# A change to a kernel

A Trainium2 kernel in Tile for eight cores. Each change is traced through the code before it is run; then its result is given, and at the end why.

## The inputs

From the reference program:

~~~python
D_MODEL = 1024
BATCH = 1
SEQ = 256
DEPTH = 2
GRID_W = 64
CTX_LEN = 256
N_HEADS = 16
N_KV_HEADS = 4
HEAD_DIM = 64
GROUP = N_HEADS // N_KV_HEADS
ROPE_THETA = 10000.0
ROPE_PAIRS_PER_AXIS = HEAD_DIM // 4
Q_BLOCK = 128
D_CONV = D_MODEL
CONV_K = 31
CONV_PAD = (CONV_K - 1) // 2
D_FF = 2816
N_EXPERTS = 8
TOP_K = 2
D_EXPERT = 3584
MOE_BLOCK = 128
N_BRANCHES = 2
N_MOD = 6
EPS = 1e-6
Q_W = N_HEADS * HEAD_DIM
KV_W = N_KV_HEADS * HEAD_DIM
OFF_K = Q_W
OFF_V = OFF_K + KV_W
OFF_CONV = OFF_V + KV_W
OFF_GATE = OFF_CONV + 2 * D_CONV
IN_W = OFF_GATE + N_BRANCHES * D_MODEL
N_DENSE = (DEPTH + 1) // 2
N_MOE = DEPTH // 2
kernel_name = "hybrid_gqa_conformer_moe_dit"
_drawn_inputs = setup_float32
def setup_float32(seed: int = 0) -> dict:
    key = jax.random.key(0)
    ks = iter(jax.random.split(key, 40))
    def nrm(shape, scale):
        return jax.random.normal(next(ks), shape, jnp.float32) * scale
    def gain(shape):
        return 1.0 + nrm(shape, 0.02)
    D = D_MODEL
    return {
        "x": nrm((BATCH, SEQ, D), 1.0),
        "c": nrm((BATCH, D), 1.0),
        "ctx": nrm((BATCH, CTX_LEN, D), 1.0),
        "c_ctx": nrm((D,), 1.0),
        "w_ada": nrm((DEPTH, D, N_MOD * D), D ** -0.5),
        "b_ada": nrm((DEPTH, N_MOD * D), 0.02),
        "g_mix": gain((DEPTH, D)),
        "g_ffn": gain((DEPTH, D)),
        "w_in": nrm((DEPTH, D, IN_W), D ** -0.5),
        "q_norm": gain((DEPTH, HEAD_DIM)),
        "k_norm": gain((DEPTH, HEAD_DIM)),
        "w_attn_o": nrm((DEPTH, Q_W, D), Q_W ** -0.5),
        "conv_dw": nrm((DEPTH, CONV_K, D_CONV), CONV_K ** -0.5),
        "conv_b": nrm((DEPTH, D_CONV), 0.02),
        "conv_ln_g": gain((DEPTH, D_CONV)),
        "conv_ln_b": nrm((DEPTH, D_CONV), 0.02),
        "w_conv_o": nrm((DEPTH, D_CONV, D), D_CONV ** -0.5),
        "w_out": nrm((DEPTH, D, D), D ** -0.5),
        "w_ff_gate": nrm((N_DENSE, D, D_FF), D ** -0.5),
        "w_ff_up": nrm((N_DENSE, D, D_FF), D ** -0.5),
        "w_ff_down": nrm((N_DENSE, D_FF, D), D_FF ** -0.5),
        "w_router": nrm((N_MOE, D, N_EXPERTS), D ** -0.5),
        "b_router": nrm((N_MOE, N_EXPERTS), 0.01),
        "w_moe_gate": nrm((N_MOE, N_EXPERTS, D, D_EXPERT), D ** -0.5),
        "w_moe_up": nrm((N_MOE, N_EXPERTS, D, D_EXPERT), D ** -0.5),
        "w_moe_down": nrm((N_MOE, N_EXPERTS, D_EXPERT, D), D_EXPERT ** -0.5),
        "g_final": gain((D,)),
    }
def setup_float32(seed=0):
    import zlib
    import numpy as np
    out = dict(_drawn_inputs(seed))
    spreads = {}
    factors = {'q_norm': 8.0,
     'k_norm': 8.0,
     'conv_b': 6.684,
     'conv_ln_g': 2.709,
     'conv_ln_b': 3.606,
     'g_final': 7.786,
     'b_router': 3.212}
    for name, (base, spread) in spreads.items():
        noise = np.random.default_rng([zlib.crc32(name.encode()), seed]).standard_normal(out[name].shape)
        drawn = base * np.exp(spread * noise) if base else spread * noise
        out[name] = __import__('jax').numpy.asarray(drawn.astype(out[name].dtype))
    for name, factor in factors.items():
        out[name] = (out[name] * factor).astype(out[name].dtype)
    return out
def setup_inputs():
    return {k: jnp.asarray(v).astype(jnp.bfloat16) for k, v in setup_float32(0).items()}
~~~

## The kernel

This version passes the check below. Parts that the changes do not touch are left out, as marked.

~~~python
import numpy as np
import ml_dtypes
import concourse.bass as bass
import concourse.tile as tile
from concourse import mybir
F32 = mybir.dt.float32
F16 = mybir.dt.float16
B16 = mybir.dt.bfloat16
I32 = mybir.dt.int32
A = mybir.ActivationFunctionType
OP = mybir.AluOpType
AX = mybir.AxisListType
ENG = mybir.EngineType
ALL8 = ("core_a", "core_b", "hbm")
EPS = 1e-6
BIG = 11264
def input_shard_spec():
    return {
# ... lines 19 to 27 left out
        "w_ff_gate": (None, None, ALL8),
        "w_ff_up": (None, None, ALL8),
        "w_ff_down": (None, ALL8, None),
        "w_router": (None, ALL8, None),
        "w_moe_gate": (None, None, None, ALL8),
        "w_moe_up": (None, None, None, ALL8),
        "w_moe_down": (None, None, ALL8, None),
# ... lines 35 to 61 left out
def kernel(tc, ins, outs):
    nc = tc.nc
    V, S, T, G = nc.vector, nc.scalar, nc.tensor, nc.gpsimd
    pid = nc.partition_id()
    kvh = pid // 2
    grp = [list(range(8))]
    WAIT = mybir.DependencyInfo(mybir.DependencyClass.Sync, mybir.DependencyReason.SCHED_ONLY)
    with (
        tc.sbuf_pool(name="cst", bufs=1) as cp,
        tc.sbuf_pool(name="ex", bufs=1) as ep,
        tc.sbuf_pool(name="big", bufs=6) as bp,
        tc.sbuf_pool(name="act", bufs=1) as ap,
    ):
        pctx = tc.psum_pool(name="ps", bufs=1)
        pcur = [pctx.__enter__(), 6]
        def mmt(shape=(128, 512), name="mm"):
            return pcur[0].tile(list(shape), F32, name=name, tag="mm", bufs=pcur[1])
        def smt(shape, name="sm"):
            return pcur[0].tile(list(shape), F32, name=name, tag="sm", bufs=2)
        gate = {"after": None}
        def wdma(out, in_):
            d = nc.sync.dma_start(out=out, in_=in_)
# ... lines 84 to 89 stand in the diff
        s0 = s0ctx.__enter__()
        tf_np, tb_np, io_np = _tables()
        bA, bB, bC, bF, bM0, bM1 = [big(n) for n in ("bA", "bB", "bC", "bF", "M0", "M1")]
        crow = cp.tile([16, 128], B16, name="crow")
        xf = s0.tile([128, 4, 1024], B16, name="xf")
        xo = s0.tile([128, 4, 128], B16, name="xo")
        tb = cp.tile([128, tb_np.shape[1]], B16, name="tb")
        nc.sync.dma_start(out=xf[:, 0:2, :], in_=ins["x"][0].rearrange("(i p) f -> p i f", p=128))
        nc.scalar.dma_start(out=crow[0:8, :], in_=ins["c"][0, :].rearrange("(k f) -> k f", f=128))
        nc.scalar.dma_start(out=crow[8:16, :], in_=ins["c_ctx"][:].rearrange("(k f) -> k f", f=128))
        nc.scalar.dma_start(out=tb[:], in_=nc.inline_tensor(tb_np, name="tb_c")[:, :])
        nc.sync.dma_start(out=xf[:, 2:4, :], in_=ins["ctx"][0].rearrange("(i p) f -> p i f", p=128))
        adc = bC[:, 0:2048].rearrange("p (k j f) -> p k j f", k=8, j=2)
        wad = ins["w_ada"][0].rearrange("(k p) (j f) -> p k j f", p=128, f=1024)
        for j in (1, 0):
            nc.sync.dma_start(out=adc[:, :, j, :], in_=wad[:, :, j, bass.ds(pid * 128, 128)])
        nc.scalar.dma_start(out=xo[:, 0:2, :], in_=ins["x"][0][:, bass.ds(pid * 128, 128)].rearrange("(i p) f -> p i f", p=128))
        nc.scalar.dma_start(out=xo[:, 2:4, :], in_=ins["ctx"][0][:, bass.ds(pid * 128, 128)].rearrange("(i p) f -> p i f", p=128))
        WIN = ((0, 1536, 128), (128, 2560, 128), (256, 0, 128), (448, 1024, 64), (512, 1280, 64), (576, 3584, 128), (704, 4608, 128))
        def load_win(l, b, parts):
            t = b[:, 0:6656].rearrange("p (k f) -> p k f", k=8)
# ... lines 111 to 124 stand in the diff
            nc.scalar.dma_start(out=rows[16 + 6 * l:22 + 6 * l, :],
                                in_=ins["b_ada"][l].rearrange("(j f) -> j f", f=1024)[:, bass.ds(pid * 128, 128)])
        for nm, r in (("g_mix", 28), ("g_ffn", 30), ("conv_b", 32), ("conv_ln_g", 34), ("conv_ln_b", 36)):
            nc.gpsimd.dma_start(out=rows[r:r + 2, :], in_=ins[nm][:, :])
        for nm, r in (("q_norm", 39), ("k_norm", 41)):
            for hh in range(2):
                nc.gpsimd.dma_start(out=rows[r:r + 2, hh * 64:hh * 64 + 64], in_=ins[nm][:, :])
        nc.scalar.dma_start(out=rows[43:105, :], in_=ins["conv_dw"].rearrange("l k f -> (l k) f"))
        tf = cp.tile([128, tf_np.shape[1]], F32, name="tf")
# ... lines 134 to 138 left out
        hs16 = cp.tile([128, 2], F16, name="hs16")
        V.tensor_copy(hs16[:], tb[:, 640:642])
        id16 = cp.tile([128, 128], F16, name="id16")
        V.tensor_copy(id16[:], idb)
        one16 = cp.tile([128, 1], F16, name="one16")
        V.memset(one16[:], 1.0)
        oneb = cp.tile([128, 1], B16, name="oneb")
        V.memset(oneb[:], 1.0)
        epst = cp.tile([128, 2], F32, name="epst")
        V.memset(epst[:, 0:1], EPS)
# ... lines 149 to 154 stand in the diff
        c_ps = smt([128, 16])
        T.matmul(c_ps[:], crow[:], tb[0:16, 0:16], start=True, stop=True)
        cth = cp.tile([128, 16], F32, name="cth")
        S.activation(cth[:], c_ps[:], A.Tanh, scale=0.5)
        V.tensor_scalar(cth[:], cth[:], 0.5, 0.5, OP.mult, OP.add)
        V.tensor_tensor(cth[:], cth[:], c_ps[:], OP.mult)
        cs = cp.tile([128, 8, 4], F16, name="cs")
        ctv = cth[:].rearrange("p (v k) -> p k v", v=2)
        V.tensor_copy(cs[:, :, 0:2], ctv)
        V.tensor_tensor(cs[:, :, 2:4], ctv, cs[:, :, 0:2], OP.subtract)
        def warm(n):
            w = smt([128, 512], name="warm")
            for _ in range(n):
                T.matmul(w[:], idb, tb[:, 0:512], start=True, stop=True)
        def colls(bufs, n):
            return tc.collective(replica_groups=grp, shared_outs=[b[:] for b in bufs], sems=n)
        def ag(cc, sem, dst, src):
            inc = cc.remote_dma_broadcast_einops(dst, src, remote_sem=sem, repeat="R p f -> S p R f")
            cc.wait_inc(sem, inc, acquire=[dst])
        def a2a(cc, sem, dst, src):
            inc = cc.remote_dma_broadcast_einops(dst, src, remote_sem=sem, rearrange="R p S f -> S p R f")
            cc.wait_inc(sem, inc, acquire=[dst])
        def vec(r, l=0):
            return vt[:, r + l:r + l + 1]
        mod = [cp.tile([128, 6, 2], F32, name=f"mod{l}") for l in range(2)]
        modx = [cp.tile([128, 6, 2], F32, name=f"modx{l}") for l in range(2)]
        def mod_scale(l, js):
            for j in js:
                if j in (1, 4):
                    V.tensor_scalar(modx[l][:, j, :], mod[l][:, j, :], 1.0, vec(28 if j == 1 else 30, l), OP.add, OP.mult)
                elif j in (2, 5):
                    V.tensor_scalar(modx[l][:, j, :], mod[l][:, j, :], 0.5, None, OP.mult)
        EA = ep.tile([128, 8, 512], F16, name="EA")
        EB = ep.tile([128, 8, 512], F16, name="EB")
        EC = ep.tile([128, 8, 512], F16, name="EC")
        mr0 = ep.tile([128, 8, 20], F32, name="mr0")
        sb0 = ep.tile([128, 8, 8], F32, name="sb0")
        sb1 = ep.tile([128, 8, 4], F32, name="sb1")
        sb2 = ep.tile([128, 8, 4], F32, name="sb2")
        sc0 = ep.tile([128, 8, 4], F32, name="sc0")
        sc1 = ep.tile([128, 8, 26], F32, name="sc1")
        EAf = EA[:].rearrange("p r f -> p (r f)")
        EBf = EB[:].rearrange("p r f -> p (r f)")
        X = ap.tile([128, 512], F32, name="X")
        h_own = ap.tile([128, 512], F16, name="h_own")
        def split2(pool, r32, shape, nm):
            hi = pool.tile(list(shape), B16, name=f"sh{nm}")
            lo = pool.tile(list(shape), B16, name=f"sl{nm}")
            V.tensor_copy(hi[:], r32)
            V.tensor_tensor(lo[:], r32, hi[:], OP.subtract)
            return hi, lo
        def token_bcast(out_ps, hl, ntile):
            for i in range(ntile):
                for j, t in enumerate(hl):
                    T.matmul(out_ps[:, i * 128:(i + 1) * 128], t[:, i:i + 1].to_broadcast([128, 128]), idb, start=j == 0, stop=j == 1)
        def norm_own(pool, cc, sem, dst, Xsrc, a, sh, out16, nm):
            sq = pool.tile([128, 512], B16, name=f"sq{nm}")
            S.activation(sq[:], Xsrc, A.Square)
            ps = smt([128, 4])
            for i in range(4):
                T.matmul(ps[:, i:i + 1], sq[:, i * 128:(i + 1) * 128], oneb[:], start=True, stop=True)
            st = pool.tile([128, 4], F32, name=f"st{nm}")
            V.tensor_copy(st[:, 0:4], ps[:])
            ag(cc, sem, dst[:], st[:])
# ... lines 219 to 225 stand in the diff
            rb = mmt()
            token_bcast(rb, hl, 4)
            for v in range(2):
                sl = slice(v * 256, (v + 1) * 256)
                tmp = pool.tile([128, 256], F32, name=f"nt{nm}{v}")
                V.scalar_tensor_tensor(tmp[:], Xsrc[:, sl], a[:, v:v + 1], rb[:, sl], OP.mult, OP.mult)
                S.activation(out16[:, sl], tmp[:], A.Identity, bias=sh[:, v:v + 1])
            warm_act(A.Tanh, out16[0:1, 0:1])
        def make_diag(l, b):
            d = b[:, 6144:6144 + 31 * 128].rearrange("p (k f) -> p k f", k=31)
            for k in range(31):
                eng = G if k % 3 == 2 else V
                eng.tensor_scalar(d[:, k, :], idb, vec(43 + 31 * l + k), 0.5, OP.mult, OP.mult)
            return d
        def mix(l, pool, cc, sems, win, prj, hall, hlo, zall, oall, mall, statb, modx, diag, hook):
            nq = 4 if l == 0 else 2
            nt = nq * 128
            nseg = nq // 2
            fine = hlo is not None
            wc, wo, wu = prj
            def proj(o, n=nt, lo=False):
                ps = mmt((128, n))
                srcs = [hall, hlo] if lo else [hall]
                for s_, src in enumerate(srcs):
                    for k in range(8):
                        i = T.matmul(ps[:], win[:, k, o:o + 128], src[:, k, 0:n],
                                     start=s_ == 0 and k == 0, stop=s_ == len(srcs) - 1 and k == 7)
                return ps, i
            zp = pool.tile([128, nseg, 286], F16, name=f"zp{l}")
# ... lines 255 to 265 left out
            for which in range(2):
                rg = pool.tile([128, 128], B16, name=f"rg{l}{which}")
                V.tensor_scalar(rg[:], rotb, vec(39 if which == 0 else 41, l), None, OP.mult)
                rgs.append(rg)
# ... lines 270 to 272 left out
            ga, gi = proj(0)
            hook("inproj", gi)
            gg, _ = proj(128)
            tg = pool.tile([128, nt], F32, name=f"tg{l}")
            S.activation(tg[:], gg[:], A.Tanh, scale=0.5)
            V.scalar_tensor_tensor(zp[:, :, 15:271], tg[:].rearrange("p (s t) -> p s t", s=nseg), 1.0,
                                   ga[:].rearrange("p (s t) -> p s t", s=nseg), OP.add, OP.mult)
            G.tensor_copy(win[:, :, 384:448], win[:, :, 448:512])
            sq2 = [pool.tile([128, nt], F16, name=f"qs{l}", tag="q1"), pool.tile([128, 512], F16, name=f"ks{l}", tag="k1")]
            raw, t1s = [], []
            for which in range(2):
                nn = nq if which == 0 else 4
                ps, _ = proj(256, lo=fine) if which == 0 else proj(384, 512, lo=fine)
# ... lines 286 to 301 left out
            for k in range(31):
                T.matmul(cv[:], diag[:, k, :], zp[:, :, k:k + 256], start=k == 0, stop=k == 30)
                if k == 9:
                    st_ps = smt([128, 4, 4])
                    for i in range(4):
                        if i < nq:
                            T.matmul(st_ps[:, i, 0:2], sq2[0][:, i * 128:(i + 1) * 128], hs16[:], start=True, stop=True)
                        T.matmul(st_ps[:, i, 2:4], sq2[1][:, i * 128:(i + 1) * 128], hs16[:], start=True, stop=True)
                    S.activation(rs[:, 0:nq, 0:2], st_ps[:, 0:nq, 0:2], A.Sqrt, scale=64.0, bias=eps64)
                    S.activation(rs[:, :, 2:4], st_ps[:, :, 2:4], A.Sqrt, bias=eps1)
                    V.reciprocal(rs[:], rs[:])
                    rhl = split2(pool, rs[:], [128, 4, 4], f"rs{l}")
                    for which in range(2):
                        ro = mmt((128, 256))
# ... lines 316 to 320 left out
                        G.tensor_tensor(t1s[which][:, 0:256], t1s[which][:, 0:256], t2[:], OP.add)
                if k == 17:
                    for which in (1, 0):
                        nn = nq if which == 0 else 4
                        rb = mmt((128, nn * 128))
# ... lines 326 to 336 left out
                        if fine:
                            l16 = pool.tile([128, nn * 128], F16, name=f"l16{l}{which}")
                            (G if which else V).tensor_tensor(l16[:], t1[:], h16[:], OP.subtract)
                        hl[which] = (h16, l16)
            (qh, ql), (kh, kl) = hl[0], hl[1]
            zc = pool.tile([128, nt], F16, name=f"zc{l}")
            S.activation(zc[:], cv[:], A.Identity, bias=vec(32, l))
            zq = pool.tile([128, nt], B16, name=f"zq{l}")
            V.tensor_tensor(zq[:], zc[:], zc[:], OP.mult)
            v_ps = mmt((128, 4, 64))
            for i in range(4):
                for k in range(8):
                    vi = T.matmul(v_ps[:, i, :], hall[:, k, i * 128:(i + 1) * 128], win[:, k, 512:576], start=k == 0, stop=k == 7)
            hook("conv", vi)
            cs_ps = smt([128, nq, 2])
            for i in range(nq):
                T.matmul(cs_ps[:, i, 0:1], zc[:, i * 128:(i + 1) * 128], one16[:], start=True, stop=True)
                T.matmul(cs_ps[:, i, 1:2], zq[:, i * 128:(i + 1) * 128], oneb[:], start=True, stop=True)
            cst = pool.tile([128, nq * 2], F32, name=f"cst{l}")
            V.tensor_copy(cst[:], cs_ps[:].rearrange("p i s -> p (i s)"))
            ag(cc, sems[0], statb[:], cst[:])
            S.copy(vx[:, :, 0:64], v_ps[:])
            def rowmax(h):
                hp = slice(h * 64, h * 64 + 64)
                for i in range(nq):
                    n = 512 if i < 2 else 256
                    sp = mmt((128, n))
# ... lines 364 to 384 stand in the diff
            V.tensor_copy(mxv[:, :, 0:4], mh[:])
# ... lines 386 to 401 stand in the diff
                hp = slice(h * 64, h * 64 + 64)
                nk = 4 if seg == 0 else 2
                po = h * hw // 2 + seg * 4
                qsl = slice(seg * 256, (seg + 1) * 256)
                for kt2 in range(nk // 2):
                    sp = mmt((128, 2, 256))
                    for kq in range(2):
                        kt = kt2 * 2 + kq + (2 if seg else 0)
                        ksl = slice(kt * 128, (kt + 1) * 128)
                        T.matmul(sp[:, kq, :], kh[hp, ksl], qh[hp, qsl], start=True, stop=False, skip_group_check=True)
                        if fine:
                            T.matmul(sp[:, kq, :], kl[hp, ksl], qh[hp, qsl], start=False, stop=False, skip_group_check=True)
                            T.matmul(sp[:, kq, :], kh[hp, ksl], ql[hp, qsl], start=False, stop=False, skip_group_check=True)
                        for i in range(2):
                            j = seg * 2 + i
                            T.matmul(sp[:, kq, i * 128:(i + 1) * 128], nsel[hp, j:j + 1].to_broadcast([64, 128]), mt[hp, :],
# ... lines 418 to 432 stand in the diff
                op = mmt((128, 4, 65))
                for i in range(2):
                    for h in range(2):
                        po = h * hw // 2 + seg * 4
                        for kt in range(nk):
                            T.matmul(op[:, i * 2 + h, :], pts[:, po + kt, i * 128:(i + 1) * 128],
                                     vx[:, kt + (2 if seg else 0), :], start=kt == 0, stop=kt == nk - 1)
                rc = pool.tile([128, 4], F32, name=f"rc{l}{seg}")
# ... lines 441 to 481 stand in the diff
            tc.manual_schedule(engines={ENG.PE, ENG.DVE, ENG.Activation, ENG.Pool, ENG.SP}),
        ):
            sm = cc.sems
            ss = s0.tile([128, 4], F32, name="ss")
            jk0 = s0.tile([128, 1024], B16, name="jk0")
            jk1 = s0.tile([128, 1024], B16, name="jk1")
            for i in (0, 2):
                S.activation(jk0[:], xf[:, i, :], A.Square, accum_out=ss[:, i:i + 1])
                V.scalar_tensor_tensor(jk1[:], xf[:, i + 1, :], 1.0, xf[:, i + 1, :], OP.mult, OP.mult, accum_out=ss[:, i + 1:i + 2])
            rx = s0.tile([128, 4], F32, name="rx")
            S.activation(rx[:], ss[:], A.Sqrt, scale=1.0 / 1024, bias=eps1)
            V.reciprocal(rx[:], rx[:])
            rxh = split2(s0, rx[:], [128, 4], "rx")
            xt_ps = mmt()
            for i in range(4):
                T.matmul(xt_ps[:, i * 128:(i + 1) * 128], xo[:, i, :], idb, start=True, stop=True)
            S.copy(X[:], xt_ps[:])
            rb0 = mmt()
            token_bcast(rb0, rxh, 4)
            vt_ps = smt([128, 128])
            T.matmul(vt_ps[:], rows[:], idb, start=True, stop=True)
            vt = cp.tile([128, 128], F32, name="vt")
            V.tensor_copy(vt[:], vt_ps[:])
            th = s0.tile([128, 512], F32, name="th")
            for j in (1, 0):
# ... lines 507 to 509 left out
                V.tensor_scalar(mod[0][:, j, :], mps[:, 0:2], vec(16 + j), None, OP.add)
                V.tensor_tensor(mod[0][:, j, :], mod[0][:, j, :], mps[:, 2:4], OP.add)
                if j == 1:
                    mod_scale(0, (1,))
                    for v in range(2):
                        sl = slice(v * 256, (v + 1) * 256)
                        V.scalar_tensor_tensor(th[:, sl], X[:, sl], modx[0][:, 1, v:v + 1], rb0[:, sl], OP.mult, OP.mult)
            h_lo = s0.tile([128, 512], F16, name="h_lo")
            for v in range(2):
                sl = slice(v * 256, (v + 1) * 256)
                S.activation(h_own[:, sl], th[:, sl], A.Identity, bias=mod[0][:, 0, v:v + 1])
                V.scalar_tensor_tensor(h_lo[:, sl], th[:, sl], mod[0][:, 0, v:v + 1], h_own[:, sl], OP.add, OP.subtract)
            ag(cc, sm[0], EA[:], h_own[:])
            ag(cc, sm[1], EB[:], h_lo[:])
            warm_act(A.Tanh, h_own[0:1, 0:1])
            warm(9)
            diag0 = make_diag(0, bC)
            ffn = [bB[:, 0:2816].rearrange("p (k f) -> p k f", k=8), bB[:, 2816:5632].rearrange("p (k f) -> p k f", k=8),
                   bB[:, 5632:8704].rearrange("p (k f) -> p k f", k=3)]
            adr = [bC[:, 2048:6144], bM1[:, 0:6144]]
            cs_own = cp.tile([128, 4], F16, name="cs_own")
            V.tensor_copy(cs_own[:], cs[:, bass.ds(pid, 1), :].rearrange("p a f -> p (a f)"))
            fpay = ap.tile([128, 8, 20], F32, name="fpay")
            def mod_rest():
                ps = mmt((128, 8, 10, 4))
                for jj in range(10):
                    for r in range(8):
                        src = adr[0][:, jj * 1024 + r * 128:jj * 1024 + r * 128 + 128] if jj < 4 else \
                            adr[1][:, (jj - 4) * 1024 + r * 128:(jj - 4) * 1024 + r * 128 + 128]
                        T.matmul(ps[:, r, jj, :], src, cs_own[:], start=True, stop=True)
                V.tensor_reduce(fpay[:].rearrange("p r (j v) -> p r j v", v=2),
                                ps[:].rearrange("p r j (h v) -> p r j v h", h=2), AX.X, OP.add)
                a2a(cc, sm[2], mr0[:], fpay[:])
            def mod_finish():
                red = cp.tile([128, 20], F32, name="red")
                V.tensor_reduce(red[:], mr0[:].rearrange("p r f -> p f r"), AX.X, OP.add)
                for l, (j0, c0) in enumerate(((2, 0), (0, 8))):
                    V.tensor_tensor(mod[l][:, j0:6, :], red[:, c0:c0 + (6 - j0) * 2].rearrange("p (j v) -> p j v", v=2),
# ... lines 548 to 571 stand in the diff
                mix(0, mp0, cc, sm[3:7], win0, proj_views(bA), EA, EB, EB[:], EC[:], EA[:], sb0, modx[0], diag0, hook0)
            with tc.sbuf_pool(name="ffn", bufs=1, reuse_waits="tile") as fp:
                mod0, modx0, mod1, modx1 = mod[0], modx[0], mod[1], modx[1]
                norm_own(fp, cc, sm[7], sb1, X[:], modx0[:, 4, :], mod0[:, 3, :], h_own, "n2")
                ag(cc, sm[8], EB[:], h_own[:])
                warm(9)
                wg, wup, wdn = ffn
                hid = fp.tile([128, 3, 512], F16, name="hid")
                for m in range(3):
                    w = 128 if m < 2 else 96
                    g_ps = mmt()
                    u_ps = mmt()
# ... lines 584 to 592 stand in the diff
                    S.activation(tt[0:w], g_ps[0:w, :], A.Tanh, scale=0.5)
                    V.scalar_tensor_tensor(tt[0:w], tt[0:w], 1.0, g_ps[0:w, :], OP.add, OP.mult)
                    V.tensor_tensor(hid[0:w, m, :], tt[0:w], u_ps[0:w, :], OP.mult)
                part = fp.tile([128, 8, 512], F16, name="part")
                for s in range(8):
                    y_ps = mmt()
# ... lines 599 to 601 left out
                    if s % 2:
                        V.tensor_copy(part[:, s, :], y_ps[:])
                    else:
                        S.copy(part[:, s, :], y_ps[:])
                a2a(cc, sm[9], EC[:], part[:])
                warm(9)
# ... lines 608 to 614 stand in the diff
                norm_own(fp, cc, sm[10], sb2, X[:], modx1[:, 1, :], mod1[:, 0, :], h_own, "n3")
                ag(cc, sm[11], EA[:], h_own[:])
                warm(9)
                wrb = cp.tile([128, 8], B16, name="wrb")
                nc.sync.dma_start(out=wrb[:], in_=ins["w_router"][0])
                brb = cp.tile([128, 8], B16, name="brb")
                nc.sync.dma_start(out=brb[:], in_=ins["b_router"][0:1, :].to_broadcast([128, 8]))
                gfb = cp.tile([128, 128], B16, name="gfb")
                nc.sync.dma_start(out=gfb[:], in_=ins["g_final"][bass.ds(pid * 128, 128)].unsqueeze(0).to_broadcast([128, 128]))
                iot = cp.tile([128, 512], F16, name="iot")
# ... lines 625 to 640 stand in the diff
                tc.psum_pool(name="psm", bufs=1, reuse_waits="tile") as pm,
            ):
                pcur[:] = [pm, 4]
                UB = EBf[:, 0:2048].bitcast(B16).rearrange("p (r f) -> p r f", r=8)
                xa = mp.tile([128, 256], F32, name="xa", tag="w1")
                V.tensor_scalar(xa[:], X[:, 0:256], modx1[:, 4, 0:1], None, OP.mult)
                sq = mp.tile([128, 256], B16, name="sqr", tag="w4")
                S.activation(sq[:], X[:, 0:256], A.Square)
# ... lines 649 to 655 left out
                ag(cc, sm[16], sc1[:], rpo[:])
                warm_act(A.Sqrt, rpo[0:1, 0:1])
# ... lines 658 to 661 left out
                ut_ps = mmt((128, 2, 128))
# ... lines 663 to 672 left out
                G.memset(hb, 0.0)
                hids = [mp.tile([128, 4, 256], B16, name=f"hd{i}") for i in range(2)]
                sls = [mp.tile([128, 4, 256], B16, name=f"sl{i}") for i in range(1)]
                for t in hids + sls:
                    G.memset(t[:], 0.0)
                dg = mp.tile([128, 128], F16, name="dg")
                V.tensor_scalar(dg[:], idb, mod1[:, 5, 0:1], None, OP.mult)
                warm(3)
                rr = mp.tile([128, 26], F32, name="rr")
                V.tensor_reduce(rr[:], sc1[:].rearrange("p r f -> p f r"), AX.X, OP.add)
                r2 = mp.tile([128, 2], F32, name="r2")
                S.activation(r2[:], rr[:, 0:18].rearrange("p (i f) -> p i f", f=9)[:, :, 8], A.Sqrt, scale=1.0 / 1024, bias=eps1)
                V.reciprocal(r2[:], r2[:])
                u_own = mp.tile([128, 256], B16, name="u_own", tag="w5")
                for i in range(2):
                    V.scalar_tensor_tensor(u_own[:, i * 128:(i + 1) * 128], ut_ps[:, i, :], r2[:, i:i + 1], shb[:], OP.mult, OP.add)
                ag(cc, sm[17], UB, u_own[:])
                V.tensor_tensor(rr[:, 18:26], rr[:, 18:26], brb[:], OP.add)
# ... lines 691 to 693 left out
                for i in range(2):
                    V.scalar_tensor_tensor(lg[:, i, :], rr[:, i * 9:i * 9 + 8], r2[:, i:i + 1], rr[:, 18:26], OP.mult, OP.add)
# ... lines 696 to 718 left out
                nm = mp.tile([128, 2], F32, name="nm")
# ... lines 720 to 765 left out
                def gate_up(e):
# ... lines 767 to 769 left out
                    for m2 in range(2):
                        gp, up = mmt((128, 2, 256)), ups[m2]
                        for mm_ in range(2):
                            m = m2 * 2 + mm_
                            mo = m * 128 if m < 3 else 320
                            for ps, c0 in ((gp, mo), (up, 448 + mo)):
                                for k in range(8):
                                    T.matmul(ps[:, mm_, :].shape_from_register(pe_sh[e]), g[:, k, c0:c0 + 128],
                                             hp[:, k, :].shape_from_register(pe_sh[e]), start=k == 0, stop=k == 7)
                        S.activation(sl[:, 2 * m2:2 * m2 + 2, :].shape_from_register(ac_sh[e]), gp[:].shape_from_register(ac_sh[e]), A.Silu)
# ... lines 780 to 784 left out
                def down(e):
                    d = moe[e][1]
                    hd = hids[e % 2]
                    for s2 in range(4):
                        ps = mmt((128, 2, 256))
# ... lines 790 to 797 left out
                        else:
                            S.activation(o.shape_from_register(ac_sh[e]), ps[:].shape_from_register(ac_sh[e]), A.Identity)
                    V.tensor_copy(part[:, :, bass.ds(starts[e], 256)], hb)
                def combine_matrix():
                    V.tensor_scalar(dn[:], dn[:], 1.0, None, OP.add)
                    V.reciprocal(dn[:], dn[:])
# ... lines 804 to 808 left out
                    V.tensor_tensor(gp1[:], gp1[:], pos1[:], OP.add)
# ... lines 810 to 815 left out
                    V.tensor_reduce(gg2[:], gx[:], AX.X, OP.add)
                    V.tensor_scalar(gm8[:], gm8[:], 1.0, None, OP.subtract)
                    gs = mp.tile([128, 2, 512], F16, name="gs", tag="w2")
                    gs2 = mp.tile([128, 512], F16, name="gs2")
                    for i in range(2):
                        V.tensor_scalar(gs[:, i, :], iot[:], gm8[:, i, 0:1], gg2[:, i, 0:1], OP.is_equal, OP.mult)
                        V.tensor_scalar(gs2[:], iot[:], gm8[:, i, 1:2], gg2[:, i, 1:2], OP.is_equal, OP.mult)
                        V.tensor_tensor(gs[:, i, :], gs[:, i, :], gs2[:], OP.add)
                    return gs
                def combine_t(gs):
                    gT = mp.tile([128, 4, 256], F16, name="gT")
                    for c2 in range(2):
                        gps = smt([128, 2, 256])
                        for c in range(2):
                            for i in range(2):
                                T.matmul(gps[:, c, i * 128:(i + 1) * 128], gs[:, i, (c2 * 2 + c) * 128:(c2 * 2 + c + 1) * 128],
                                         id16[:], start=True, stop=True)
                        V.tensor_copy(gT[:, c2 * 2:c2 * 2 + 2, :], gps[:])
# ... lines 834 to 850 stand in the diff
                        gT = combine_t(gs)
                    if e + 2 < 8:
                        if e + 3 < 8:
                            sels[e + 3] = sel_of(e + 3)
                        dispatch(e + 2)
                down(7)
                a2a(cc, sm[18], EC[:], part[:, :, 0:512])
                xf_ps = mmt((128, 2, 128))
                for i in range(2):
                    T.matmul(xf_ps[:, i, :], X[:, i * 128:(i + 1) * 128], ident, start=i == 0, stop=False, skip_group_check=True)
                warm(9)
                ysb = mp.tile([128, 4, 128], F16, name="ysb", tag="w1")
                yps = [smt([128, 2, 128]) for _ in range(2)]
                for c in range(4):
                    for r in range(8):
                        T.matmul(yps[c // 2][:, c % 2, :], EC[:, r, c * 128:(c + 1) * 128], dg[:], start=r == 0, stop=r == 7)
# ... lines 867 to 876 left out
                for i in range(2):
                    S.activation(jk[:], xf_ps[:, i, :], A.Square, accum_out=fs[:, i:i + 1])
# ... lines 879 to 883 left out
                V.tensor_tensor(payb[:, 2:4], fs[:], fh[:], OP.subtract)
                fin = EAf[:, 0:2080].rearrange("p (r f) -> p r f", r=8)
                ag(cc, sm[19], fin, pay[:])
                warm_act(A.Sqrt, fs[0:1, 0:1])
# ... lines 888 to 891 left out
                V.tensor_reduce(fr[:], fst[:].rearrange("p i h r -> p i (h r)"), AX.X, OP.add)
                S.activation(fr[:], fr[:], A.Sqrt, scale=1.0 / 1024, bias=eps1)
                V.reciprocal(fr[:], fr[:])
                ob = EBf[:, 0:2048].bitcast(B16).rearrange("p (i r f) -> p i r f", i=2, r=8)
                V.tensor_scalar(ob[:, 0], fin[:, :, 0:128], fr[:, 0:1], None, OP.mult)
                S.activation(ob[:, 1], fin[:, :, 128:256], A.Copy, scale=fr[:, 1:2])
                nc.sync.dma_start(out=outs[0][0, 0:128, :], in_=ob[:, 0].rearrange("p r f -> p (r f)"))
                nc.scalar.dma_start(out=outs[0][0, 128:256, :], in_=ob[:, 1].rearrange("p r f -> p (r f)"))
~~~

## The check

Each version is built for the chip and then run in the instruction-level simulator with its race detector on. The run must end, and the outputs must be finite and agree with the reference within bounds. A version can fail by a data race, a semaphore race, a deadlock, NaN or inf, wrong values, a read of memory that it has not written, or a refusal by the build. The simulator fills memory that was never written with NaN and refuses most reads of bytes that still belong to an earlier tile. Tile gives a tile its slot at its first write; tiles of one tag take their slots in the order in which the code first writes them, while other ready work may be reordered; a deadlock over slots is found when the kernel is built.

## Change 1, to the kernel above

~~~diff
--- before.py
+++ after.py
@@ -84,6 +84,16 @@
             if gate["after"] is not None:
                 tc.add_manual_dep(d.ins, gate["after"].ins.name, WAIT)
             return d
+        queue = []
+        def later(us, out, in_):
+            queue.append((us, out, in_))
+        def flush(inst, budget):
+            gate["after"] = inst
+            while queue and budget >= queue[0][0] * 0.8:
+                us, out, in_ = queue.pop(0)
+                wdma(out() if callable(out) else out, in_)
+                budget -= us
+            gate["after"] = None
         def big(name):
             return bp.tile([128, BIG], B16, name=name, tag="big")
         s0ctx = tc.sbuf_pool(name="start", bufs=1)
@@ -111,14 +121,15 @@
             w = ins["w_in"][l].rearrange("(k p) f -> p k f", p=128)
             for o, off, n in parts:
                 ix = pid if n == 128 else kvh
-                wdma(t[:, :, o:o + n], w[:, :, off:off + (1024 if n == 128 else 256)][:, :, bass.ds(ix * n, n)])
+                later(1.46 if n == 128 else 0.73, t[:, :, o:o + n], w[:, :, off:off + (1024 if n == 128 else 256)][:, :, bass.ds(ix * n, n)])
             return t
         def proj_views(b):
             return [b[:, 6656 + 1024 * i:6656 + 1024 * (i + 1)].rearrange("p (k f) -> p k f", k=8) for i in range(3)]
         def load_proj(l, b):
             for t, nm in zip(proj_views(b), ("w_conv_o", "w_attn_o", "w_out")):
-                wdma(t, ins[nm][l].rearrange("(k p) f -> p k f", p=128))
+                later(1.46, t, ins[nm][l].rearrange("(k p) f -> p k f", p=128))
         win0 = load_win(0, bA, WIN[:4])
+        flush(None, 99)
         rows = cp.tile([128, 128], B16, name="rows")
         V.memset(rows[:], 0.0)
         for l in range(2):
@@ -149,6 +160,8 @@
         V.memset(epst[:, 1:2], 64 * EPS)
         eps1, eps64 = epst[:, 0:1], epst[:, 1:2]
         scr = cp.tile([128, 4], F32, name="scr")
+        mhalf = cp.tile([128, 4], F32, name="mhalf")
+        V.memset(mhalf[:], -0.5)
         def warm_act(func, src):
             S.activation(scr[0:1, 0:1], src, func, scale=0.0)
         warm_act(A.Tanh, epst[0:1, 0:1])
@@ -219,7 +232,8 @@
             warm_act(A.Sqrt, st[0:1, 0:1])
             warm(5)
             r = pool.tile([128, 4], F32, name=f"r{nm}")
-            V.tensor_reduce(r[:], dst[:].rearrange("p r f -> p f r"), AX.X, OP.add)
+            ri = V.tensor_reduce(r[:], dst[:].rearrange("p r f -> p f r"), AX.X, OP.add)
+            flush(ri, 2.9)
             S.activation(r[:], r[:], A.Sqrt, scale=1.0 / 1024, bias=eps1)
             V.reciprocal(r[:], r[:])
             hl = split2(pool, r[:], [128, 4], nm)
@@ -364,21 +378,10 @@
                     T.matmul(sp[:], qh[hp, i * 128:(i + 1) * 128], kh[hp, 512 - n:512], start=True, stop=True)
                     V.tensor_reduce(mr[:, h, i:i + 1], sp[:], AX.X, OP.max)
             rowmax(0)
-            sr = pool.tile([128, nq, 2], F32, name=f"sr{l}")
-            V.tensor_reduce(sr[:].rearrange("p i s -> p (i s)"), statb[:].rearrange("p r f -> p f r"), AX.X, OP.add)
-            V.tensor_scalar(sr[:], sr[:], 1.0 / 1024, None, OP.mult)
-            vr = pool.tile([128, 2, nq], F32, name=f"vr{l}")
-            V.tensor_tensor(vr[:, 0, :], sr[:, :, 0], sr[:, :, 0], OP.mult)
-            V.tensor_tensor(vr[:, 0, :], sr[:, :, 1], vr[:, 0, :], OP.subtract)
-            V.tensor_scalar(vr[:, 0, :], vr[:, 0, :], 0.0, None, OP.max)
-            S.activation(vr[:, 0, :], vr[:, 0, :], A.Sqrt, bias=eps1)
             rowmax(1)
             tga = pool.tile([128, nt], F32, name=f"tga{l}")
             tgc = pool.tile([128, nt], F32, name=f"tgc{l}")
-            S.activation(tga[:], proj(576)[0][:], A.Tanh, scale=0.5)
-            V.reciprocal(vr[:, 0, :], vr[:, 0, :])
-            V.tensor_tensor(vr[:, 1, :], vr[:, 0, :], sr[:, :, 0], OP.mult)
-            vhl = split2(pool, vr[:], [128, 2, nq], f"vr{l}")
+            S.activation(tgc[:], proj(704)[0][:], A.Tanh, scale=0.5)
             mh = pool.tile([128, 2, 4], B16, name=f"mh{l}")
             V.tensor_copy(mh[:], mr[:])
             mxv = mx[:].rearrange("p (h f) -> p h f", h=2)
@@ -386,16 +389,21 @@
             V.tensor_tensor(mxv[:, :, 4:8], mr[:], mxv[:, :, 0:4], OP.subtract)
             mt_ps = smt([128, 128])
             T.matmul(mt_ps[:], mx[:], ident, start=True, stop=True)
+            gps = mmt((128, nt))
+            def gate_part(ks):
+                for k in ks:
+                    T.matmul(gps[:], win[:, k, 576:704], hall[:, k, 0:nt], start=k == 0, stop=k == 7)
+            gate_part(range(0, 4))
+            sr = pool.tile([128, nq, 2], F32, name=f"sr{l}")
+            si = V.tensor_reduce(sr[:].rearrange("p i s -> p (i s)"), statb[:].rearrange("p r f -> p f r"), AX.X, OP.add)
+            hook("stat", si)
+            vr = pool.tile([128, 2, nq], F32, name=f"vr{l}")
+            V.scalar_tensor_tensor(vr[:, 0, :], sr[:, :, 0], -1.0 / 1024, sr[:, :, 0], OP.mult, OP.mult)
             mt = pool.tile([128, 128], B16, name=f"mt{l}")
             V.tensor_copy(mt[:], mt_ps[:])
-            b1 = mmt((128, nt))
-            b2 = mmt((128, nt))
-            for j, b in enumerate((b1, b2)):
-                token_bcast(b, [t[:, j, :] for t in vhl], nq)
-            zn = pool.tile([128, nt], F32, name=f"zn{l}", tag="z2")
-            V.tensor_tensor(zn[:], zc[:], b1[:], OP.mult)
-            V.tensor_tensor(zn[:], zn[:], b2[:], OP.subtract)
-            S.activation(tgc[:], proj(704)[0][:], A.Tanh, scale=0.5)
+            V.tensor_tensor(vr[:, 0, :], vr[:, 0, :], sr[:, :, 1], OP.add)
+            V.tensor_scalar(vr[:, 0, :], vr[:, 0, :], 0.0, 1024 * EPS, OP.max, OP.add)
+            G.tensor_tensor(vr[:, 0, :], vr[:, 0, :], mhalf[:, 0:nq], OP.pow)
             hw = 8 if nseg == 1 else 12
             pts = pool.tile([128, hw, 256], F16, name=f"pts{l}")
             def expo(h, seg):
@@ -418,15 +426,25 @@
                                      start=False, stop=True, skip_group_check=True)
                     S.activation(pts[:, po + kt2 * 2:po + kt2 * 2 + 2, :], sp[:], A.Exp)
             expo(0, 0)
+            V.scalar_tensor_tensor(vr[:, 1, :], vr[:, 0, :], 1.0 / 32, sr[:, :, 0], OP.mult, OP.mult)
+            V.tensor_scalar(vr[:, 0, :], vr[:, 0, :], 32.0, None, OP.mult)
+            vhl = split2(pool, vr[:], [128, 2, nq], f"vr{l}")
+            b1 = mmt((128, nt))
+            b2 = mmt((128, nt))
+            for j, b in enumerate((b1, b2)):
+                token_bcast(b, [t[:, j, :] for t in vhl], nq)
+            zn = pool.tile([128, nt], F32, name=f"zn{l}", tag="z2")
+            V.tensor_tensor(zn[:], zc[:], b1[:], OP.mult)
+            V.tensor_tensor(zn[:], zn[:], b2[:], OP.subtract)
+            expo(1, 0)
             S.activation(tg[:], zn[:], A.Tanh, scale=hln[:, 0:1], bias=hln[:, 1:2])
             V.tensor_scalar(zn[:], zn[:], vec(34, l), vec(36, l), OP.mult, OP.add)
             z_own = pool.tile([128, nt], F16, name=f"z_own{l}", tag="q1")
             V.scalar_tensor_tensor(z_own[:], tg[:], 1.0, zn[:], OP.add, OP.mult)
             ag(cc, sems[1], zall, z_own[:])
-            for seg in range(nseg):
+            for seg in range(1, nseg):
                 for h in range(2):
-                    if (h, seg) != (0, 0):
-                        expo(h, seg)
+                    expo(h, seg)
             o16 = pool.tile([128, nq, 128], F16, name=f"o16{l}")
             for seg in range(nseg):
                 nk = 4 if seg == 0 else 2
@@ -441,41 +459,55 @@
                 V.reciprocal(rc[:], op[:, :, 64])
                 V.tensor_tensor(o16[:, seg * 2:seg * 2 + 2, :].rearrange("p i (h d) -> p (i h) d", h=2), op[:, :, 0:64],
                                 rc[:].unsqueeze(2).to_broadcast([128, 4, 64]), OP.mult)
+            gate_part(range(4, 8))
             ot_ps = mmt((128, nt))
             for i in range(nq):
                 T.matmul(ot_ps[:, i * 128:(i + 1) * 128], o16[:, i, :], id16[:], start=True, stop=True)
             o_own = pool.tile([128, nt], F16, name=f"o_own{l}")
             S.copy(o_own[:], ot_ps[:])
             ag(cc, sems[2], oall, o_own[:])
+            S.activation(tga[:], gps[:], A.Tanh, scale=0.5)
             cps = mmt((128, nt))
             for k in range(8):
-                T.matmul(cps[:], wc[:, k, :], zall[:, k, :], start=k == 0, stop=k == 7)
+                ci = T.matmul(cps[:], wc[:, k, :], zall[:, k, :], start=k == 0, stop=k == 7)
+                if k == 0:
+                    hook("zl", ci)
             m2 = pool.tile([128, nt], F32, name=f"m2{l}", tag="z2")
             V.scalar_tensor_tensor(m2[:], tgc[:], 1.0, cps[:], OP.add, OP.mult)
-            hook("oag", None)
             aps = mmt((128, nt))
             for k in range(8):
                 ai = T.matmul(aps[:], wo[:, k, :], oall[:, k, :], start=k == 0, stop=k == 7)
+                if k == 0:
+                    hook("aps", ai)
             V.scalar_tensor_tensor(tga[:], tga[:], 1.0, aps[:], OP.add, OP.mult)
             m_own = pool.tile([128, nt], F16, name=f"m_own{l}", tag="k1")
             V.scalar_tensor_tensor(m_own[:], m2[:], 0.5, tga[:], OP.mult, OP.add)
             ag(cc, sems[3], mall, m_own[:])
-            warm(9 if l == 0 else 5)
+            hook("mwait", None)
+            warm(8)
             wps = mmt((128, nt))
             for k in range(8):
                 wi = T.matmul(wps[:], wu[:, k, :], mall[:, k, :], start=k == 0, stop=k == 7)
-            hook("wout", wi)
+                if k == 0:
+                    hook("wout", wi)
             for v in range(nseg):
                 sl = slice(v * 256, (v + 1) * 256)
                 V.scalar_tensor_tensor(X[:, sl], wps[:, sl], modx[:, 2, v:v + 1], X[:, sl], OP.mult, OP.add)
-        def load_moe(e, b):
-            g = b[:, 0:7168].rearrange("p (k f) -> p k f", k=8)
-            d = b[:, 7168:BIG].rearrange("p (k f) -> p k f", k=4)
-            wdma(g[:, :, 0:448], ins["w_moe_gate"][0, e].rearrange("(k p) f -> p k f", p=128))
-            wdma(g[:, :, 448:896], ins["w_moe_up"][0, e].rearrange("(k p) f -> p k f", p=128))
-            wdma(d[:, 0:3, :], ins["w_moe_down"][0, e][0:384, :].rearrange("(k p) f -> p k f", p=128))
-            wdma(d[:, 3, :], ins["w_moe_down"][0, e][320:448, :])
-            return g, d
+        def load_moe(e, b=None):
+            def tile_of():
+                if e not in moe:
+                    bb = b if b is not None else big(f"M{e}")
+                    moe[e] = (bb[:, 0:7168].rearrange("p (k f) -> p k f", k=8), bb[:, 7168:BIG].rearrange("p (k f) -> p k f", k=4))
+                return moe[e]
+            for c0, nm in ((0, "w_moe_gate"), (448, "w_moe_up")):
+                for kh in (0, 4):
+                    later(1.39, lambda c0=c0, kh=kh: tile_of()[0][:, kh:kh + 4, c0:c0 + 448],
+                          ins[nm][0, e][kh * 128:kh * 128 + 512, :].rearrange("(k p) f -> p k f", p=128))
+            for ko in (0, 2):
+                n = min(2, 3 - ko)
+                later(0.79 * n, lambda ko=ko, n=n: tile_of()[1][:, ko:ko + n, :],
+                      ins["w_moe_down"][0, e][ko * 128:(ko + n) * 128, :].rearrange("(k p) f -> p k f", p=128))
+            later(0.79, lambda: tile_of()[1][:, 3, :], ins["w_moe_down"][0, e][320:448, :])
         moe = {}
         with (
             colls([EA, EB, EC, mr0, sb0, sb1, sb2, sc0, sc1], 24) as cc,
@@ -548,24 +580,31 @@
                                     vt[:, 16 + 6 * l + j0:22 + 6 * l].unsqueeze(2).to_broadcast([128, 6 - j0, 2]), OP.add)
                 mod_scale(0, (2, 4, 5))
                 mod_scale(1, (1, 2, 4, 5))
-            win1 = bF[:, 0:6656].rearrange("p (k f) -> p k f", k=8)
             def hook0(ev, inst):
-                if inst is not None:
-                    gate["after"] = inst
                 if ev == "inproj":
                     load_win(0, bA, WIN[4:])
                     load_proj(0, bA)
-                    wdma(adr[0], ins["w_ada"][0][bass.ds(pid * 128, 128), 2048:6144])
-                    wdma(adr[1], ins["w_ada"][1][bass.ds(pid * 128, 128), :])
-                    wdma(ffn[0], ins["w_ff_gate"][0].rearrange("(k p) f -> p k f", p=128))
-                if ev == "conv":
-                    wdma(ffn[1], ins["w_ff_up"][0].rearrange("(k p) f -> p k f", p=128))
-                    wdma(ffn[2][:, 0:2, :], ins["w_ff_down"][0][0:256, :].rearrange("(k p) f -> p k f", p=128))
-                    wdma(ffn[2][0:96, 2, :], ins["w_ff_down"][0][256:352, :])
-                    moe[0] = load_moe(0, bM0)
-                if ev == "oag":
+                    later(3.14, adr[0], ins["w_ada"][0][bass.ds(pid * 128, 128), 2048:6144])
+                    later(4.77, adr[1], ins["w_ada"][1][bass.ds(pid * 128, 128), :])
+                    later(2.19, ffn[0], ins["w_ff_gate"][0].rearrange("(k p) f -> p k f", p=128))
+                    flush(inst, 99)
+                    later(2.15, ffn[1], ins["w_ff_up"][0].rearrange("(k p) f -> p k f", p=128))
+                    later(1.56, ffn[2][:, 0:2, :], ins["w_ff_down"][0][0:256, :].rearrange("(k p) f -> p k f", p=128))
+                    later(0.6, ffn[2][0:96, 2, :], ins["w_ff_down"][0][256:352, :])
+                    load_moe(0, bM0)
+                    load_win(1, bF, WIN)
+                    load_proj(1, bF)
+                    load_moe(1, bM1)
+                if ev == "stat":
+                    flush(inst, 5.8)
+                if ev == "zl":
+                    flush(inst, 2.8)
+                if ev == "aps":
+                    flush(inst, 2.0)
+                if ev == "mwait":
                     mod_rest()
                 if ev == "wout":
+                    flush(inst, 2.9)
                     mod_finish()
             s0ctx.__exit__(None, None, None)
             with tc.sbuf_pool(name="mix0", bufs=1, reuse_waits="tile") as mp0:
@@ -584,9 +623,8 @@
                     for k in range(8):
                         i0 = T.matmul(g_ps[0:w, :], wg[:, k, m * 128:m * 128 + w], EB[:, k, :], start=k == 0, stop=k == 7)
                     if m == 0:
-                        gate["after"] = i0
-                        load_win(1, bF, WIN)
-                        load_proj(1, bF)
+                        load_moe(2)
+                        flush(i0, 18)
                     for k in range(8):
                         T.matmul(u_ps[0:w, :], wup[:, k, m * 128:m * 128 + w], EB[:, k, :], start=k == 0, stop=k == 7)
                     tt = fp.tile([128, 512], F32, name=f"tt{m}")
@@ -608,7 +646,9 @@
                 diag1 = make_diag(1, bC)
                 r_ps = mmt()
                 for r in range(8):
-                    T.matmul(r_ps[:], id16[:], EC[:, r, :], start=r == 0, stop=r == 7)
+                    ri = T.matmul(r_ps[:], id16[:], EC[:, r, :], start=r == 0, stop=r == 7)
+                    if r == 0:
+                        flush(ri, 2.9)
                 for v in range(2):
                     sl = slice(v * 256, (v + 1) * 256)
                     V.scalar_tensor_tensor(X[:, sl], r_ps[:, sl], modx0[:, 5, v:v + 1], X[:, sl], OP.mult, OP.add)
@@ -625,16 +665,23 @@
                 nc.sync.dma_start(out=iot[:], in_=nc.inline_tensor(io_np, name="iot_c")[:, :])
                 wr32 = cp.tile([128, 8], F32, name="wr32")
                 V.tensor_copy(wr32[:], wrb[:])
+            load_moe(3)
             def hook1(ev, inst):
-                if inst is not None:
-                    gate["after"] = inst
                 if ev == "inproj":
-                    moe[1] = load_moe(1, bM1)
-                    moe[2] = load_moe(2, big("M2"))
+                    flush(inst, 11.5)
                 if ev == "conv":
-                    moe[3] = load_moe(3, big("M3"))
+                    load_moe(4)
+                if ev == "stat":
+                    flush(inst, 4.3)
+                if ev == "zl":
+                    flush(inst, 1.5)
+                if ev == "aps":
+                    flush(inst, 1.5)
+                if ev == "wout":
+                    load_moe(5)
+                    flush(inst, 2.9)
             with tc.sbuf_pool(name="mix1", bufs=1, reuse_waits="tile") as mp1:
-                mix(1, mp1, cc, sm[12:16], win1, proj_views(bF), EA, None, EB[:, :, 0:256], EC[:, :, 0:256], EA[:, :, 0:256], sc0, modx1, diag1, hook1)
+                mix(1, mp1, cc, sm[12:16], bF[:, 0:6656].rearrange("p (k f) -> p k f", k=8), proj_views(bF), EA, None, EB[:, :, 0:256], EC[:, :, 0:256], EA[:, :, 0:256], sc0, modx1, diag1, hook1)
             pctx.__exit__(None, None, None)
             with (
                 tc.sbuf_pool(name="moe", bufs=1, reuse_waits="tile") as mp,
@@ -834,17 +881,15 @@
                     return gT
                 sels[2] = sel_of(2)
                 d0 = dispatch(0)
-                gate["after"] = d0
-                moe[4] = load_moe(4, big("M4"))
-                moe[5] = load_moe(5, big("M5"))
+                flush(d0, 99)
                 dispatch(1)
                 for e in range(8):
                     gate_up(e)
                     if e >= 1:
                         down(e - 1)
                         if e <= 2:
-                            gate["after"] = None
-                            moe[5 + e] = load_moe(5 + e, big(f"M{5 + e}"))
+                            load_moe(5 + e)
+                            flush(None, 99)
                     if e == 0:
                         gs = combine_matrix()
                     if e == 1:
~~~

### Trace

1. Hunks in order.
- `queue`, `later`, `flush`: DMAs are held in a FIFO and issued against a budget, gated on the instruction that `flush` is given, if any.
- `load_win`, `load_proj`: use the FIFO; `flush(None, 99)` follows the first `load_win`.
- `mhalf`: a [128,4] F32 tile of -0.5.
- `norm_own`: flush 2.9 after its reduce.
- `mix`: the LayerNorm statistics move after `mt_ps` and use `OP.pow` on Pool; `gps` (tag mm) is accumulated in two halves; `tgc` and `tga` swap order; `expo(1, 0)` moves up; hooks stat, zl, aps, mwait and wout change.
- `load_moe`: lazy tile, seven queued DMAs.
- `hook0`, `hook1`, the ffn part and the expert loop: new queueing and flush points.

2. Does every load stand in the program before its reader, and does none land too early? In `hook0` at inproj the first flush of 99 drains win 3.65, proj 4.38, 3.14, 4.77 and 2.19, about 18 in all. Left in order are ffn 2.15, 1.56, 0.6; M0 4×1.39, 1.58, 0.79, 0.79; win1 (five of 1.46, two of 0.73); proj1 3×1.46; M1.
- stat 5.8: 2.15, 1.56, 0.6 and one 1.39 go, leaving 0.10. All ffn weights are now written.
- zl 2.8: two 1.39. aps 2.0: one 1.39, leaving 0.61 < 1.264.
- wout 2.9: 1.58 and 0.79, leaving 0.53 < 0.632.
- norm n2 2.9: 0.79 and the first win1 piece, leaving 0.65.
- ffn 18: the remaining win1 (7.30), proj1 (4.38) and four M1 pieces (5.56) leave 0.76.
So all of bF is written before `mix(1, ...)` reads it.

3. M1 shares bM1 with `adr[1] = bM1[:, 0:6144]`. Could M1 overwrite it before `mod_rest` reads it? The first M1 DMA is issued in the ffn flush; `mod_rest` runs at `hook("mwait", None)` in mix 0, earlier in program order. Tile therefore orders the write after the reads. `adr[0]` lies in bC 2048:6144, clear of diag0 at 6144.

4. Remaining loads. The `r_ps` flush of 2.9 sends M1 1.58 and 0.79; n3 sends 0.79 and the first M2 piece. Mix 1 inproj 11.5: the M2 rest costs 7.33, leaving 4.17, then three M3 pieces. stat 4.3: M3 1.39, 1.58, 0.79, leaving 0.54. zl 1.5: the last 0.79, leaving 0.71. aps 1.5: one M4 piece. wout 2.9: two more. `flush(d0, 99)` drains M4 and M5 (about 13). M6 and M7 go at e = 1 and 2 with budget 99. Each `moe[e]` is thus set before `gate_up(e)`; `tile_of` creates it once, and the lambda defaults freeze `c0`, `kh`, `ko`, `n`. The shapes agree: 4×128 = 512 source rows against [128,4,448]; the down part covers rows 0-383 plus 320-447.

5. Six slots of tag big: bA, bB, bC, bF, M0, M1. Can a lazy tile wait on a slot freed only by later code? M2 (n3) is the seventh; bA's last use is `wu` in mix 0. M3 (mix 1 inproj) can have bB, finished by the ffn down products. M4 (mix 1 aps) can have bC: diag1's matmuls are already issued. M5 (after `d0`) can have bF, done after wout. M6 follows `down(0)`, M7 `down(1)`. Every freeing instruction precedes the DMA in program order, so the in-order SP queue forms no cycle.

6. PSUM. Tag mm has 6 slots and sm 2, eight banks. `gps` is held from `gate_part(range(0, 4))` to the late tga `A.Tanh`. Between them come two sp tiles, b1, b2, two sp, for l = 0 two more, op tiles and `ot_ps`. Each is evacuated by ACT or DVE work that does not need `gps`, so five free slots suffice when slots come from a free pool. A strict rotation would block, but free slots are what Tile hands out. `start=k == 0` clears only its own bank, so other groups leave the partial sum intact, as the Trainium skill's PSUM page describes zero regions. The only read follows `stop` at k = 7.

7. `gate_part(range(4, 8))` reads `hall`, which is EA, and `mall` is also EA. Can another core's m_own land on EA first? A sender's m_own needs `aps` over all cores' o_own; each o_own comes from `ot_ps`, issued on the PE after `gate_part(range(4, 8))`. The Trainium skill's TensorE page says matmuls complete in program order, so arrival of o_own proves the EA reads are finished. The half sits before `ot_ps`, which closes the question.

8. EB as `zall`: z_own depends on statb from every core, sent after the cs matmuls, which follow the q/k projections that read EB. Unchanged. `mod_rest` now sends after the m_own gather; mr0 is a separate buffer with its own `sm[2]`, and all cores share that order. `mod_finish` inside the k loop at k == 0 shows only DVE work, before the X update reads modx[:, 2]. The lines of `mod_finish` are all printed, and the gap in wps leaves its accumulation intact.

9. Arithmetic: vr0 = -S1²/1024 + S2 = 1024·var; max 0, plus 1024·EPS; to the power -0.5 this is rstd/32. vr1 = vr0/32·S1 = rstd·S1/1024 = rstd·mean, computed before vr0 is scaled by 32. b1 and b2 come after both. Correct, and positive under the power.

10. Pow operands: vr and mhalf are SBUF F32 of [128,nq], so Pool touches no PSUM. Whether Pool takes pow in a two-tensor instruction the Trainium skill does not say; no printed line refuses it. DVE→Pool→DVE waits come from Tile.

11. Tags: zn and m2 share z2; m2 is written after z_own has read zn. z_own follows the qs tile of q1, read at k == 9. mhalf adds 32 bytes a partition (16 of data, padded). `mt` still waits behind the stat reduce on DVE, but statb was sent by all cores beforehand.

12. Weighing: no certain fault was found. The riskiest new access is the late half of `gate_part` on EA, closed by its place before `ot_ps`. Residual doubt lies in the Pool power and in slot choice while `gps` is held. The forecast is that the version passes.

Verdict before the run: it passes the check (chance of passing: 80 in 100).

### Result

The version passed the check.

## Why change 1 passed

A near version failed with a data race:

~~~text
concourse.bass_interp.WorkerRaceCondition: Worker process crashed during simulation: 1 (exit code 1), 2 (exit code 1), 3 (exit code 1), 4 (exit code 1), 5 (exit code 1), 6 (exit code 1), 7 (exit code 1), 8 (exit code 1)
Worker 1 raised bass_rust.RaceCondition: Multi-core race on EA_186: prior op issued by core 0, current op issued by core 5 (detected on core 0)
WRITE(EA_186) without proper synchronization with prior op READ(EA_186) which is core 0 PE instruction #657, but this WRITE is only synchronized with core 0 PE instructions through #645.
[cut]
~~~

From that version to this one:

~~~diff
--- before.py
+++ after.py
@@ -390,4 +390,9 @@
             mt_ps = smt([128, 128])
             T.matmul(mt_ps[:], mx[:], ident, start=True, stop=True)
+            gps = mmt((128, nt))
+            def gate_part(ks):
+                for k in ks:
+                    T.matmul(gps[:], win[:, k, 576:704], hall[:, k, 0:nt], start=k == 0, stop=k == 7)
+            gate_part(range(0, 4))
             sr = pool.tile([128, nq, 2], F32, name=f"sr{l}")
             si = V.tensor_reduce(sr[:].rearrange("p i s -> p (i s)"), statb[:].rearrange("p r f -> p f r"), AX.X, OP.add)
@@ -455,4 +460,5 @@
                 V.tensor_tensor(o16[:, seg * 2:seg * 2 + 2, :].rearrange("p i (h d) -> p (i h) d", h=2), op[:, :, 0:64],
                                 rc[:].unsqueeze(2).to_broadcast([128, 4, 64]), OP.mult)
+            gate_part(range(4, 8))
             ot_ps = mmt((128, nt))
             for i in range(nq):
@@ -461,5 +467,5 @@
             S.copy(o_own[:], ot_ps[:])
             ag(cc, sems[2], oall, o_own[:])
-            S.activation(tga[:], proj(576)[0][:], A.Tanh, scale=0.5)
+            S.activation(tga[:], gps[:], A.Tanh, scale=0.5)
             cps = mmt((128, nt))
             for k in range(8):
~~~

The place most likely to break is `EA`. `mix(0, ...)` receives it as both `hall` and `mall`, so the gate projection's reads of `hall` must end on every core before any peer pushes `m_own` with `ag(cc, sems[3], mall, m_own[:])`.

What protects it is the position of `gate_part(range(4, 8))`, before `ot_ps`. A core's `o_own` is copied from `ot_ps` and sent by `ag(cc, sems[2], oall, o_own[:])`. The TensorE page states that matmuls complete in program order, so a sent `o_own` implies finished reads of EA. A peer's `m_own` needs `aps`, which reads `oall`, and `cc.wait_inc` makes those reads wait for the full count. The chain therefore runs from the last EA read to the remote write.

The near version had `S.activation(tga[:], proj(576)[0][:], A.Tanh, scale=0.5)` after the `sems[2]` send. Its eight matmuls read `hall` with no later send before `sems[3]` to cover them. The message fits: core 5's WRITE to EA is ordered with core 0's PE only through #645, while the READ is #657. The message names no line, but core 5's push fills slice 5 of EA (`S p R f`), so #657 is likely the projection matmul with k = 5, which reads `hall[:, 5, 0:nt]`.

On a chip. No chip run of this version is shown, and a pass in the simulator leaves that open.

The trace in hindsight. The forecast was right, and step 7 decided it: it asked about a peer's `m_own` landing on EA and closed it with the send of `o_own` after `gate_part(range(4, 8))`.

Step 8 holds: the lines of `mod_finish` are all printed, and they show only DVE work.

The flush sums of steps 2 and 4 recount correctly. Step 6 rested on a guess about free slots while `gps` is held; the passing build settles that, and it also settles that Pool accepts `OP.pow` with two tensors.

To carry over. When a projection is moved later in a kernel whose gather destination reuses its input buffer, check that its last read still precedes, on the in-order TensorE queue, the matmul whose result is sent to release the peers' writes.
